# A change to a kernel

A Trainium2 kernel in Tile. Each change is traced through the code before it is run; then its result is given, and at the end why.

## The inputs

From the reference program:

~~~python
D_MODEL = 1024
BATCH = 1
SEQ = 512
DEPTH = 2
GRID_W = 64
CTX_LEN = 256
D_MIX = D_MODEL
POOL_WINDOWS = (2, 4, 8, 16)
D_POOL = D_MIX // 4
POOL_GROUP = D_POOL // len(POOL_WINDOWS)
SWA_HEADS = 4
SWA_KV_HEADS = 2
SWA_HEAD_DIM = 64
SWA_WINDOW = 128
BLOCK = 128
MLA_HEADS = 4
MLA_NOPE = 64
MLA_ROPE = 32
MLA_V = 64
MLA_Q_RANK = 256
MLA_KV_RANK = 128
SGU_HEADS = 4
SGU_WIDTH = D_MIX // 4
SGU_HEAD_DIM = SGU_WIDTH // SGU_HEADS
SGU_CHUNK = 128
D_FF = 4 * D_MODEL
ROPE_BASE = 10000.0
DN_ALPHA = (2 * DEPTH) ** 0.25
DN_BETA = (8 * DEPTH) ** -0.25
N_MOD = 6
EPS = 1e-6
W_POOL = D_POOL
W_SWA_Q = SWA_HEADS * SWA_HEAD_DIM
W_MLA_CQ = MLA_Q_RANK
W_SGU = 2 * SGU_WIDTH
W_SWA_KV = SWA_KV_HEADS * SWA_HEAD_DIM
W_MLA_CKV = MLA_KV_RANK
W_MLA_KR = MLA_ROPE
C_POOL = 0
C_SWA_Q = C_POOL + W_POOL
C_MLA_CQ = C_SWA_Q + W_SWA_Q
C_SGU = C_MLA_CQ + W_MLA_CQ
C_KV = C_SGU + W_SGU
C_SWA_K = C_KV
C_SWA_V = C_SWA_K + W_SWA_KV
C_MLA_CKV = C_SWA_V + W_SWA_KV
F32 = jnp.float32
def setup_inputs(seed: int = 0) -> dict:
    key = jax.random.key(seed)
    ks = jax.random.split(key, 32)
    L, D = DEPTH, D_MODEL
    def nrm(i, shape, s):
        return jax.random.normal(ks[i], shape, F32) * s
    gate_offset = jnp.repeat(jnp.array([0., 0., 1., 0., 0., 1.], F32), D)
    return {
        'x': nrm(0, (BATCH, SEQ, D), 1.0),
        'c': nrm(1, (BATCH, D), 1.0),
        'ctx': nrm(2, (BATCH, CTX_LEN, D), 1.0),
        'c_ctx': nrm(3, (D,), 1.0),
        'w_ada': nrm(4, (L, D, N_MOD * D), 0.25 * D ** -0.5),
        'b_ada': nrm(5, (L, N_MOD * D), 0.02) + gate_offset,
        'w_in': nrm(6, (L, D, D_IN), D ** -0.5),
        'pool_w': nrm(7, (L, len(POOL_WINDOWS), POOL_GROUP, POOL_GROUP), POOL_GROUP ** -0.5),
        'pool_scale': 1.0 + nrm(8, (L, D_POOL), 0.1),
        'swa_sink': nrm(9, (L, SWA_HEADS), 0.5),
        'mla_q_norm': 1.0 + nrm(10, (L, MLA_Q_RANK), 0.02),
        'mla_w_uq': nrm(11, (L, MLA_Q_RANK, MLA_HEADS * (MLA_NOPE + MLA_ROPE)), MLA_Q_RANK ** -0.5),
        'mla_kv_norm': 1.0 + nrm(12, (L, MLA_KV_RANK), 0.02),
        'mla_w_ukv': nrm(13, (L, MLA_KV_RANK, MLA_HEADS * (MLA_NOPE + MLA_V)), MLA_KV_RANK ** -0.5),
        'sgu_norm_g': 1.0 + nrm(14, (L, SGU_WIDTH), 0.02),
        'sgu_norm_b': nrm(15, (L, SGU_WIDTH), 0.02),
        'sgu_w': nrm(16, (L, SGU_HEADS, SGU_CHUNK, SGU_CHUNK), SGU_CHUNK ** -0.5),
        'sgu_b': 1.0 + nrm(17, (L, SGU_HEADS, SGU_CHUNK), 0.02),
        'w_out': nrm(18, (L, D_MIX, D), D_MIX ** -0.5 * DN_BETA),
        'ln1_g': 1.0 + nrm(19, (L, D), 0.02),
        'ln1_b': nrm(20, (L, D), 0.02),
        'w_ff1': nrm(21, (L, D, D_FF), D ** -0.5),
        'w_ff2': nrm(22, (L, D_FF, D), D_FF ** -0.5 * DN_BETA),
        'ln2_g': 1.0 + nrm(23, (L, D), 0.02),
        'ln2_b': nrm(24, (L, D), 0.02),
    }
def setup_inputs(seed=0):
    import zlib
    import numpy as np
    out = dict(_drawn_inputs(seed))
    spreads = {}
    factors = {'ctx': 3.365,
     'swa_sink': 35.816,
     'mla_q_norm': 8.0,
     'mla_kv_norm': 8.0,
     'sgu_norm_g': 8.0,
     'sgu_norm_b': 8.0,
     'sgu_b': 8.0}
    for name, (base, spread) in spreads.items():
        noise = np.random.default_rng([zlib.crc32(name.encode()), seed]).standard_normal(out[name].shape)
        drawn = base * np.exp(spread * noise) if base else spread * noise
        out[name] = __import__('jax').numpy.asarray(drawn.astype(out[name].dtype))
    for name, factor in factors.items():
        out[name] = (out[name] * factor).astype(out[name].dtype)
    return out
~~~

## The kernel

This version passes the check below. Parts that the changes do not touch are left out, as marked.

~~~python
import math
from contextlib import ExitStack
import numpy as np
import concourse.bass as bass
import concourse.tile as tile
from concourse import mybir
from concourse.masks import make_identity
F32 = mybir.dt.float32
F32R = mybir.dt.float32r
AF = mybir.ActivationFunctionType
ALU = mybir.AluOpType
AX = mybir.AxisListType
PSUM = bass.MemoryType.PSUM
DRAM = bass.MemoryType.DRAM
D = 1024
NL = 512
NC = 256
LT = NL // 128
CT = NC // 128
KT = D // 128
DEPTH = 2
DFF = 4096
EPS = 1e-6
ALPHA = (2 * DEPTH) ** 0.25
NEG = -1.0e30
SWA_SHUF = [i ^ 16 for i in range(32)]
MLA_SHUF = [i ^ 8 for i in range(32)]
N_RAW = 4
N_W = 8
N_Z = 16
N_T = 6
def _noSync():
    return mybir.DependencyInfo(mybir.DependencyClass.NoSync, mybir.DependencyReason.DATA)
class Trunk:
    def __init__(self, tc, ctx, A, out, dbg=None, stop=None):
        self.tc = tc
        self.nc = tc.nc
        self.A = A
        self.out = out
        self.dbg = dbg or {}
        self.n = 0
        e = ctx.enter_context
        self.pc = e(tc.tile_pool(name="pc", bufs=1))
        self.px = e(tc.tile_pool(name="px", bufs=6))
        self.pg = e(tc.tile_pool(name="pg", bufs=4))
        self.ph = e(tc.tile_pool(name="ph", bufs=16))
        self.pr = e(tc.tile_pool(name="pr", bufs=N_RAW))
        self.pw = e(tc.tile_pool(name="pw", bufs=N_W))
        self.pz = e(tc.tile_pool(name="pz", bufs=N_Z))
        self.pt = e(tc.tile_pool(name="pt", bufs=N_T))
        self.ps = e(tc.tile_pool(name="ps", bufs=4))
        self.pd = e(tc.tile_pool(name="pd", bufs=1, space=DRAM))
        self.pa = e(tc.tile_pool(name="pa", bufs=3, space=PSUM))
        self.pf = e(tc.tile_pool(name="pf", bufs=1, space=PSUM))
        self.p2 = e(tc.tile_pool(name="p2", bufs=2, space=PSUM))
    def nm(self, s):
        self.n += 1
        return f"{s}_{self.n}"
    def const(self, shape, dt, name):
        return self.pc.tile(shape, dt, name=name, tag=name)
    def X(self, shape, name):
        return self.px.tile(shape, F32, name=self.nm(name), tag="X")
    def G(self, shape, name):
        return self.pg.tile(shape, F32, name=self.nm(name), tag="G")
    def HL(self, name):
        return self.ph.tile([128, NL], F32R, name=self.nm(name), tag="HL")
    def HC(self, name):
        return self.ph.tile([128, NC], F32R, name=self.nm(name), tag="HC")
    def Z(self, name, dt=F32R):
        return self.pz.tile([128, NL + NC], dt, name=self.nm(name), tag="Z")
    def T(self, name, w=NL):
        return self.pt.tile([128, w], F32, name=self.nm(name), tag="T")
    def S1(self, name, w=1):
        return self.ps.tile([128, w], F32, name=self.nm(name), tag=name)
    def PA(self, name):
        return self.pa.tile([128, 512], F32, name=self.nm(name), tag="A")
    def PF(self, name):
        return self.pf.tile([128, 512], F32, name=self.nm(name), tag="F")
    def P2(self, name):
        return self.p2.tile([128, 1024], F32, name=self.nm(name), tag="S")
    def after(self, inst, prev):
        self.tc.add_manual_dep(inst.ins, prev.ins.name, _noSync(), reason="order")
    def mm(self, out, lhsT, rhs, start, stop):
        return self.nc.tensor.matmul(out, lhsT, rhs, start=start, stop=stop)
    def mm3(self, out, a, b, start, stop):
        i = self.mm(out, a[0], b[0], start, False)
        self.mm(out, a[0], b[1], False, False)
        self.last_mm = self.mm(out, a[1], b[0], False, stop)
        return i
    def split(self, hi, lo, src, scale=None):
        nc = self.nc
        if scale is None:
            nc.scalar.activation(out=hi, in_=src, func=AF.Copy)
            nc.vector.tensor_tensor(out=lo, in0=src, in1=hi.bitcast(F32), op=ALU.subtract)
        else:
            nc.scalar.activation(out=hi, in_=src, func=AF.Copy, scale=scale)
            nc.vector.scalar_tensor_tensor(
                out=lo, in0=src, scalar=scale, in1=hi.bitcast(F32), op0=ALU.mult, op1=ALU.subtract
            )
    def load_w(self, pieces, shape, name, gate=None):
        nc = self.nc
        raw = self.pr.tile(shape, F32, name=self.nm("raw" + name), tag="raw")
        for sl, src in pieces:
            nc.sync.dma_start(out=raw[sl], in_=src)
        hi = self.pw.tile(shape, F32R, name=self.nm("hi" + name), tag="W")
        lo = self.pw.tile(shape, F32R, name=self.nm("lo" + name), tag="W")
        i = nc.scalar.activation(out=hi, in_=raw, func=AF.Copy)
        if gate is not None:
            self.after(i, gate)
        nc.vector.tensor_tensor(out=lo, in0=raw, in1=hi.bitcast(F32), op=ALU.subtract)
        return hi, lo
    def rstd(self, out, var, scale=1.0):
        nc = self.nc
        v = self.S1("rv")
        nc.vector.tensor_scalar(out=v, in0=var, scalar1=scale, scalar2=EPS, op0=ALU.mult, op1=ALU.add)
        nc.gpsimd.tensor_tensor(out=out, in0=v, in1=self.mhalf, op=ALU.pow)
    def stats(self, src, chunks):
        nc = self.nc
        st = self.S1("bst", 6 * chunks)
        for i in range(chunks):
            nc.vector.bn_stats(out=st[:, 6 * i:6 * i + 6], in_=src(i))
        mv = self.S1("bmv", 2)
        nc.vector.bn_aggr(out=mv, in_=st)
        rs = self.S1("brs")
        self.rstd(rs, mv[:, 1:2])
        return mv[:, 0:1], rs
    def tr(self, out, in_, ident=None):
        return self.nc.tensor.transpose(out, in_, self.ident if ident is None else ident)
    def dump(self, name, ap):
        if name in self.dbg:
            self.nc.sync.dma_start(out=self.dbg[name], in_=ap)
    def setup(self):
# ... lines 133 to 145 left out
        nc.gpsimd.tensor_tensor(out=ncc.rearrange(f2), in0=ebase, in1=ncc.rearrange(f2), op=ALU.pow)
        nc.vector.tensor_scalar(out=ncc, in0=ncc, scalar1=1.0, scalar2=None, op0=ALU.add)
        nc.vector.reciprocal(out=ncc, in_=ncc)
        nc.vector.tensor_tensor(out=cc, in0=cc, in1=ncc, op=ALU.mult)
# ... lines 150 to 154 left out
    def setup_late(self):
        nc, A = self.nc, self.A
        self.identR = self.const([128, 128], F32R, "identR")
        nc.vector.tensor_copy(out=self.identR, in_=self.ident)
        mk = self.T("mk", 384)
        nc.sync.dma_start(out=mk, in_=A["mask"])
        self.mask = self.const([128, 384], F32R, "maskR")
        nc.vector.tensor_copy(out=self.mask, in_=mk)
    def ada(self, l, g, parts=((0, 1, 2, 3),)):
# ... lines 164 to 166 left out
        bt = self.pc.tile([128, 4, 128], F32, name=self.nm("badab"), tag="bada")
# ... lines 168 to 171 left out
        a = self.pc.tile([128, 4, 128], F32, name=self.nm("adaA"), tag="adaA", bufs=2)
        for part in parts:
            ps = self.PF("ada")
            for i, q in enumerate(part):
                c0 = 2048 * g + 512 * q
                for u in range(4):
                    wt = self.pr.tile([128, 2, 512], F32, name=self.nm("wada"), tag="raw")
                    nc.sync.dma_start(out=wt, in_=w[:, 2 * u:2 * u + 2, c0:c0 + 512])
                    for k in range(2):
                        for j in range(4):
                            self.mm(
                                ps[32 * j:32 * j + 32, 128 * i:128 * i + 128],
                                self.sc[:, 2 * u + k, :, :].rearrange("p b r -> p (b r)"),
# ... lines 185 to 191 left out
            nc.vector.tensor_tensor(
                out=a[:, sl, :], in0=ps[:, :128 * n].rearrange("p (q x) -> p q x", x=128), in1=bt[:, sl, :],
                op=ALU.add,
            )
        return a
    def ada_cols(self, a, name, plus_one, parts=((0, 1, 2, 3),)):
        nc = self.nc
        mc = self.pc.tile([128, 16, 2], F32, name=self.nm(name), tag=name, bufs=2)
        for part in parts:
            pt = self.PA("adaT")
            for i, q in enumerate(part):
                self.tr(pt[:, 128 * i:128 * i + 128], a[:, q, :])
                nc.vector.tensor_scalar(
                    out=mc[:, 4 * q:4 * q + 4, :],
                    in0=pt[:, 128 * i:128 * i + 128].rearrange("p (b r) -> p b r", r=32)[:, :, 0:32:16],
                    scalar1=1.0 if q // 2 in plus_one else 0.0, scalar2=None, op0=ALU.add,
                )
        return mc
    def gate_rows(self, a, half, streams):
        res = []
        for s in range(streams):
            d = self.pd.tile([1024], F32, name=self.nm("grow"), tag=self.nm("grow"))
            self.nc.sync.dma_start(
                out=d.rearrange("(q j x) -> j q x", q=2, j=4),
                in_=a[16 * s:16 * s + 97:32, 2 * half:2 * half + 2, :],
            )
            res.append(d)
        return res
    def ln_xn(self, x, dst, act=False):
        nc = self.nc
        m, rs = self.stats(lambda i: x[:, 512 * i:512 * i + 512], 2)
        if act:
            nb = self.S1("nmr")
            nc.vector.scalar_tensor_tensor(
                out=nb, in0=m, scalar=-1.0, in1=rs, op0=ALU.mult, op1=ALU.mult
            )
        for lo, hi, d in dst:
            if act:
                nc.scalar.activation(out=d, in_=x[:, lo:hi], func=AF.Identity, scale=rs, bias=nb)
            else:
                nc.vector.tensor_scalar(
                    out=d, in0=x[:, lo:hi], scalar1=m, scalar2=rs, op0=ALU.subtract, op1=ALU.mult
                )
    def affine_ln(self, x, g, b):
        nc = self.nc
        m, rs = self.stats(lambda i: x[:, 512 * i:512 * i + 512], 2)
        nc.vector.scalar_tensor_tensor(out=x, in0=x, scalar=m, in1=g, op0=ALU.subtract, op1=ALU.mult)
        nc.vector.scalar_tensor_tensor(out=x, in0=x, scalar=rs, in1=b, op0=ALU.mult, op1=ALU.add)
    def modT(self, xn, t0, t1, shift, scale, h, kts=range(KT)):
        nc = self.nc
        n = 128 * (t1 - t0)
        for kt in kts:
            pt = self.PA("hT")
            for i in range(t0, t1):
                self.tr(pt[:, 128 * (i - t0):128 * (i - t0) + 128], xn(i, kt))
            hi, lo = (t[:, 128 * t0:128 * t1] for t in h[kt])
            sc, sh = scale(kt), shift(kt)
            full = self.T("hfull")
            nc.scalar.activation(out=hi, in_=pt[:, :n], func=AF.Identity, scale=sc, bias=sh)
            if kt % 3 == 2:
                nc.scalar.activation(out=full[:, :n], in_=pt[:, :n], func=AF.Identity, scale=sc, bias=sh)
            else:
                nc.vector.tensor_scalar(
                    out=full[:, :n], in0=pt[:, :n], scalar1=sc, scalar2=sh, op0=ALU.mult, op1=ALU.add
                )
            nc.vector.tensor_tensor(out=lo, in0=full[:, :n], in1=hi.bitcast(F32), op=ALU.subtract)
    def params(self, l):
        nc, A = self.nc, self.A
        dq = nc.scalar.dma_start
        P = {}
        def t(shape, name):
            return self.pc.tile(shape, F32, name=self.nm(name), tag=name)
        P["gq"] = t([128, 2], "gq")
        dq(out=P["gq"], in_=A["mla_q_norm"][l].rearrange("(k p) -> p k", p=128))
        nc.vector.tensor_scalar(
            out=P["gq"], in0=P["gq"], scalar1=96.0 ** -0.5, scalar2=None, op0=ALU.mult
        )
        P["gkv"] = t([128, 1], "gkv")
        dq(out=P["gkv"], in_=A["mla_kv_norm"][l].rearrange("(p o) -> p o", o=1))
        P["psc"] = t([128, 2], "psc")
        dq(out=P["psc"], in_=A["pool_scale"][l].rearrange("(k p) -> p k", p=128))
        P["sink"] = t([128, 4], "sink")
# ... lines 274 to 278 left out
        for h in range(4):
            r = 64 * (h % 2)
            dq(out=P["bs"][r:r + 64, h // 2, :], in_=A["sgu_b"][l, h].partition_broadcast(64))
        P["pw"] = t([128, 2, 128], "pw")
        nc.vector.memset(P["pw"], 0.0)
        for g in range(4):
            r = 64 * (g % 2)
            dq(out=P["pw"][r:r + 64, g // 2, r:r + 64], in_=A["pool_w"][l, g])
        P["swa_t"] = self.G([128, 2, 512], "swat")
        dq(out=P["swa_t"], in_=A["rope"][0])
# ... lines 289 to 291 left out
    def rope(self, x, p0, p1, tab, shuf):
        nc = self.nc
        sh = self.T("rsh")
        nc.vector.stream_shuffle(sh[p0:p1, :NL], x[p0:p1, :NL], shuf)
        nc.vector.tensor_tensor(out=sh[p0:p1, :NL], in0=sh[p0:p1, :NL], in1=tab[p0:p1, 1, :], op=ALU.mult)
        nc.vector.tensor_tensor(out=x[p0:p1, :NL], in0=x[p0:p1, :NL], in1=tab[p0:p1, 0, :], op=ALU.mult)
        nc.vector.tensor_tensor(out=x[p0:p1, :NL], in0=x[p0:p1, :NL], in1=sh[p0:p1, :NL], op=ALU.add)
    def proj_T(self, l, hL, hC, c0, nf, evict, ctx_too, name):
        A = self.A
        w = A["w_in"][l].rearrange("(k p) n -> p k n", p=128)
        ku = 8 // nf
        big = self.P2(name)
        pl = [big[:, 512 * f:512 * f + 512] for f in range(nf)]
        if ctx_too and nf == 1:
            pc = [big[:, 512:512 + NC]]
        elif ctx_too:
            pc = [self.PA(name)[:, :NC] for _ in range(nf)]
        for u in range(nf):
            W = self.load_w(
                [((slice(None),), w[:, ku * u:ku * u + ku, c0:c0 + 128 * nf])], [128, ku, 128 * nf], name
            )
            for f in range(nf):
                st = [[W[i][:, k, 128 * f:128 * f + 128] for i in range(2)] for k in range(ku)]
                for k in range(ku):
                    kt = ku * u + k
                    self.mm3(pl[f], st[k], hL[kt], kt == 0, kt == 7)
                if ctx_too:
                    for k in range(ku):
                        kt = ku * u + k
                        self.mm3(pc[f], st[k], hC[kt], kt == 0, kt == 7)
        for f in range(nf):
            evict(f, pl[f], pc[f] if ctx_too else None)
    def proj_tok(self, l, tiles, cols, ku, evict, name):
        A = self.A
# ... lines 326 to 333 left out
        while k0 < 8:
            kn = min(ku, 8 - k0)
            pieces, o = [], 0
            for a, b in cols:
                pieces.append(((slice(None), slice(None), slice(o, o + b - a)), w[:, k0:k0 + kn, a:b]))
                o += b - a
            W = self.load_w(pieces, [128, kn, n], name)
            for (h, i), ps in zip(tiles, outs):
                for k in range(kn):
                    kt = k0 + k
                    s = [h[kt][j][:, 128 * i:128 * i + 128] for j in range(2)]
                    self.mm3(ps, s, [W[j][:, k, :] for j in range(2)], kt == 0, kt == 7)
            k0 += kn
        for j, ps in enumerate(outs):
            evict(j, ps)
    def softmax(self, S, lo, hi, keep):
        nc = self.nc
        nm = self.S1("nmax")
        nc.vector.tensor_reduce(out=nm, in_=S[:, lo:hi], axis=AX.X, op=ALU.max, negate=True)
        self.np = getattr(self, "np", 0) + 1
        if self.np % 3:
            p = self.pw.tile([128, 1024], F32, name=self.nm("p"), tag="W")
# ... lines 356 to 358 left out
        self.last_exp = nc.scalar.activation(
            out=p[:, :hi - lo], in_=S[:, lo:hi], func=AF.Exp, bias=nm, accum_out=den
        )
        rec = self.S1("rec")
# ... lines 363 to 367 left out
    def probs_T(self, p, nb):
        nc = self.nc
        pT = self.T("pT", 768)
        for b0 in range(0, nb, 4):
            b1 = min(nb, b0 + 4)
            ps = self.PA("pT")
            for b in range(b0, b1):
                self.tr(ps[:, 128 * (b - b0):128 * (b - b0) + 128], p[:, 128 * b:128 * b + 128])
            o, i = pT[:, 128 * b0:128 * b1], ps[:, :128 * (b1 - b0)]
            self.flip = getattr(self, "flip", 0) + 1
# ... lines 378 to 382 left out
    def pv(self, O, pTs, vs, q0):
        nb = len(vs[0])
        for b in range(nb):
            for j in range(2):
                self.last_pv = self.mm(
                    O[64 * j:64 * j + 64, q0:q0 + 128], vs[j][b], pTs[j][:, 128 * b:128 * b + 128],
                    b == 0, b == nb - 1,
                )
    def mixers(self, l, P, hL, hC):
        nc, A = self.nc, self.A
        full = l == 0
        tl = [(hL, i) for i in range(LT)]
        tcx = [(hC, i) for i in range(CT)]
        yL, yC = [None] * KT, [None] * KT
        CQ = [self.X([128, 4, 256], "cqL"), self.X([128, 2, 256], "cqC") if full else None]
        VG = [self.G([128, 4, 256], "vgL"), self.G([128, 2, 256], "vgC") if full else None]
        junk = self.const_junk()
        def ev_b(j, ps):
# ... lines 401 to 409 left out
            m, r = self.stats(lambda _: v, 1)
            nc.vector.tensor_scalar(out=v, in0=v, scalar1=m, scalar2=r, op0=ALU.subtract, op1=ALU.mult)
            nc.gpsimd.tensor_tensor(out=v, in0=v, in1=P["sgb"][:, 0, :], op=ALU.mult)
            nc.gpsimd.tensor_tensor(out=v, in0=v, in1=P["sgb"][:, 1, :], op=ALU.add)
        self.proj_tok(l, tl + (tcx if full else []), [(512, 768), (1024, 1280)], 2, ev_b, "wb")
        U = [self.Z("u", F32) for _ in range(2)]
        def ev_u(f, pl, pc):
            nc.scalar.activation(out=U[f][:, :NL], in_=pl, func=AF.Gelu)
            if full:
                nc.scalar.activation(out=U[f][:, NL:], in_=pc, func=AF.Gelu)
        self.proj_T(l, hL, hC, 768, 2, ev_u, full, "wu")
        V = self.X([128, 6, 128], "v")
        CKV = self.X([128, 6, 160], "ckv")
        def ev_a(j, ps):
            nc.scalar.activation(out=V[:, j, :], in_=ps[:, 0:128], func=AF.Copy)
            ss, rs = self.S1("ssk"), self.S1("rsk")
            nc.scalar.activation(out=junk[:, :128], in_=ps[:, 128:256], func=AF.Square, accum_out=ss)
            self.rstd(rs, ss, 1.0 / 128)
            nc.vector.tensor_copy(out=CKV[:, j, 128:160], in_=ps[:, 256:288])
            nc.vector.tensor_scalar(
                out=CKV[:, j, 0:128], in0=ps[:, 128:256], scalar1=rs, scalar2=None, op0=ALU.mult
            )
        self.proj_tok(l, tl + tcx, [(1408, 1696)], 3, ev_a, "wa")
        KH = [self.Z("kh") for _ in range(2)]
        KL = [self.Z("kl") for _ in range(2)]
        def k_split(src, g, a, b):
            r = 64 * g
            o = 64 - r
            nc.scalar.activation(out=KH[g][r:r + 64, a:b], in_=src[r:r + 64], func=AF.Copy)
            nc.scalar.activation(out=KH[g][o:o + 64, a:b], in_=src[r:r + 64], func=AF.Copy)
            for d in (r, o):
                nc.vector.tensor_tensor(
                    out=KL[g][d:d + 64, a:b], in0=src[r:r + 64],
                    in1=KH[g][r:r + 64, a:b].bitcast(F32), op=ALU.subtract,
                )
        def ev_k(f, pl, pc):
            kf = self.T("kf")
            nc.scalar.activation(out=kf, in_=pl, func=AF.Copy)
            self.rope(kf, 0, 128, P["swa_t"], SWA_SHUF)
            for g in range(2):
                k_split(kf, g, 0, NL)
                k_split(pc, g, NL, NL + NC)
        self.proj_T(l, hL, hC, 1280, 1, ev_k, True, "wk")
        QS = [self.Z("qs") for _ in range(4)]
        def q_split(src, h, a, b, scale):
            r = 64 * (h % 2)
            o = 64 - r
            hi = QS[h][r:r + 64, a:b]
            nc.scalar.activation(out=hi, in_=src[r:r + 64], func=AF.Copy, scale=scale)
            nc.vector.scalar_tensor_tensor(
                out=QS[h][o:o + 64, a:b], in0=src[r:r + 64], scalar=scale, in1=hi.bitcast(F32),
                op0=ALU.mult, op1=ALU.subtract,
            )
        def ev_q(f, pl, pc):
            qf = self.T("qf")
            nc.scalar.activation(out=qf, in_=pl, func=AF.Copy)
            self.rope(qf, 0, 128, P["swa_t"], SWA_SHUF)
            for j in range(2):
                q_split(qf, 2 * f + j, 0, NL, 0.125)
                if full:
                    q_split(pc, 2 * f + j, NL, NL + NC, 0.125)
        self.proj_T(l, hL, hC, 256, 2, ev_q, full, "wq")
        self.pool(l, P, hL, hC, yL, yC, full)
        self.sgu(l, P, U, VG, yL, yC, full)
        cqT = [(self.Z("cqh"), self.Z("cql")) for _ in range(2)]
        for k in range(2):
            for s, nt, c0 in ((0, LT, 0), (1, CT, NL)) if full else ((0, LT, 0),):
                pt = self.PA("cqT")
                for i in range(nt):
                    self.tr(pt[:, 128 * i:128 * i + 128], CQ[s][:, i, 128 * k:128 * k + 128])
                n = 128 * nt
                self.split(cqT[k][0][:, c0:c0 + n], cqT[k][1][:, c0:c0 + n], pt[:, :n], P["gq"][:, k:k + 1])
        ckT = (self.Z("ckh"), self.Z("ckl"))
        krf = self.T("krf", 768)
        for i0, nt, c0 in ((0, LT, 0), (LT, CT, NL)):
            n = 128 * nt
            pt = self.PA("ckT")
            for i in range(nt):
                self.tr(pt[:, 128 * i:128 * i + 128], CKV[:, i0 + i, 0:128])
            self.split(ckT[0][:, c0:c0 + n], ckT[1][:, c0:c0 + n], pt[:, :n], P["gkv"])
            pk = self.PA("krT")
            for i in range(nt):
                self.tr(pk[0:96, 128 * i:128 * i + 128], CKV[:, i0 + i, 64:160])
            nc.vector.tensor_copy(out=krf[64:96, c0:c0 + n], in_=pk[64:96, :n])
        self.rope(krf, 64, 96, P["mla_t"], MLA_SHUF)
        Wq = self.load_w(
            [((slice(None),), A["mla_w_uq"][l].rearrange("(k p) n -> p k n", p=128))], [128, 2, 384], "uq"
        )
        Wk = self.load_w([((slice(None),), A["mla_w_ukv"][l])], [128, 512], "ukv")
        VM = [self.X([128, 4, 256], "vmL"), self.X([128, 2, 256], "vmC")]
        wv = [Wk[j].rearrange("p (h c) -> p h c", c=128)[:, :, 64:128] for j in range(2)]
        for j in range(6):
            pv = self.PA("vm")
            c = 128 * j
            self.mm3(pv[:, 0:256], [ckT[0][:, c:c + 128], ckT[1][:, c:c + 128]], wv, True, True)
            dst = VM[0][:, j, :] if j < 4 else VM[1][:, j - 4, :]
            if j % 2:
# ... lines 507 to 509 left out
        def mla_prep(h, gate):
            QH, QL = self.Z("qh"), self.Z("ql")
# ... lines 512 to 514 left out
            for k in range(2):
# ... lines 516 to 519 left out
                first = first or i
            if gate is not None:
                self.after(first, gate)
            qf = self.T("mqf")
            nc.scalar.activation(out=qf[0:96, :], in_=pq[0:96, :], func=AF.Copy)
            self.rope(qf, 64, 96, P["mla_t"], MLA_SHUF)
            self.split(QH[0:96, :NL], QL[0:96, :NL], qf[0:96, :])
            if full:
                pq = self.PA("uqc")
                for k in range(2):
                    self.mm3(
                        pq[0:96, :NC], [Wq[j][:, k, 96 * h:96 * h + 96] for j in range(2)],
                        [cqT[k][j][:, NL:] for j in range(2)], k == 0, k == 1,
                    )
                self.split(QH[0:96, NL:], QL[0:96, NL:], pq[0:96, :NC])
            for a, b in ((0, NL), (NL, NL + NC)):
                pk = self.PA("uk")
                self.mm3(
                    pk[0:64, :b - a], [Wk[j][:, 128 * h:128 * h + 64] for j in range(2)],
                    [ckT[j][:, a:b] for j in range(2)], True, True,
                )
                self.split(Kh[0:64, a:b], Kl[0:64, a:b], pk[0:64, :b - a])
            self.split(Kh[64:96, :], Kl[64:96, :], krf[64:96, :])
            return (QH, QL), (Kh, Kl)
        first_qk = [None]
        def out_pair(O, n, ft, stream):
            if stream == 0:
                hi, lo = self.HL("yh"), self.HL("yl")
                yL[ft] = (hi, lo)
            else:
                hi, lo = self.HC("yh"), self.HC("yl")
                yC[ft] = (hi, lo)
            self.split(hi, lo, O[:, :n])
        def swa_pair(g):
            sc = P["sink"]
            O = self.PA("oswa")
            for i in range(LT):
                pTs = []
                k0, k1 = max(0, i - 1), min(LT, i + 2)
                nb = k1 - k0
                m0 = 128 * (k0 - (i - 1))
                w = 128 * nb
                for j in range(2):
                    h = 2 * g + j
                    S = self.P2("s")
                    a = 512 - w
                    q = QS[h][:, 128 * i:128 * i + 128]
                    f = self.mm(S[:, a:512], self.identR, self.mask[:, m0:m0 + w], True, False)
                    first_qk[0] = first_qk[0] or f
                    self.mm(S[:, a:512], q, KH[g][:, 128 * k0:128 * k1], False, False)
                    self.mm(S[:, a:512], q, KL[g][:, 128 * k0:128 * k1], False, True)
                    self.mm(S[:, 512:768], q, KH[g][:, NL:], True, False)
                    self.mm(S[:, 512:768], q, KL[g][:, NL:], False, True)
                    nc.vector.tensor_copy(out=S[:, 768:769], in_=sc[:, h:h + 1])
                    p = self.softmax(S, a, 769, w + 256)
                    pTs.append(self.probs_T(p, nb + 2))
                vs = [V[:, b, 64 * g:64 * g + 64] for b in list(range(k0, k1)) + [4, 5]]
                self.pv(O, pTs, [vs, vs], 128 * i)
            out_pair(O, NL, 2 + g, 0)
            if full:
                O = self.PA("oswc")
                for i in range(CT):
                    pTs = []
                    for j in range(2):
                        h = 2 * g + j
                        S = self.P2("sc")
                        q = QS[h][:, NL + 128 * i:NL + 128 * i + 128]
                        self.mm(S[:, 0:256], q, KH[g][:, NL:], True, False)
                        self.mm(S[:, 0:256], q, KL[g][:, NL:], False, True)
                        nc.vector.tensor_copy(out=S[:, 256:257], in_=sc[:, h:h + 1])
                        p = self.softmax(S, 0, 257, 256)
                        pTs.append(self.probs_T(p, 2))
                    vs = [V[:, b, 64 * g:64 * g + 64] for b in (4, 5)]
                    self.pv(O, pTs, [vs, vs], 128 * i)
                out_pair(O, NC, 2 + g, 1)
        def mla_pair(pr, QK):
            O = self.PA("omla")
            for i in range(LT):
                pTs, vs = [], []
                for j in range(2):
                    h = 2 * pr + j
                    (q, k) = QK[j]
                    S = self.P2("sm")
                    qs = [t[0:96, 128 * i:128 * i + 128] for t in q]
                    f = self.mm3(S[:, 0:512], qs, [t[0:96, :NL] for t in k], True, True)
                    first_qk[0] = first_qk[0] or f
                    self.mm3(S[:, 512:768], qs, [t[0:96, NL:] for t in k], True, True)
                    p = self.softmax(S, 0, 768, 768)
                    pTs.append(self.probs_T(p, 6))
                    vs.append(
                        [VM[0][:, b, 64 * h:64 * h + 64] for b in range(4)]
                        + [VM[1][:, b, 64 * h:64 * h + 64] for b in range(2)]
                    )
                self.pv(O, pTs, vs, 128 * i)
            out_pair(O, NL, 4 + pr, 0)
            if full:
                O = self.PA("omlc")
                for i in range(CT):
                    pTs, vs = [], []
                    for j in range(2):
                        h = 2 * pr + j
                        (q, k) = QK[j]
                        S = self.P2("smc")
                        qs = [t[0:96, NL + 128 * i:NL + 128 * i + 128] for t in q]
                        self.mm3(S[:, 0:256], qs, [t[0:96, NL:] for t in k], True, True)
                        p = self.softmax(S, 0, 256, 256)
                        pTs.append(self.probs_T(p, 2))
                        vs.append([VM[1][:, b, 64 * h:64 * h + 64] for b in range(2)])
                    self.pv(O, pTs, vs, 128 * i)
                out_pair(O, NC, 4 + pr, 1)
        swa_pair(0)
        first_qk[0] = None
        swa_pair(1)
        g1 = first_qk[0]
        QK0 = [mla_prep(h, g1) for h in (0, 1)]
        first_qk[0] = None
        mla_pair(0, QK0)
        g2 = first_qk[0]
        QK1 = [mla_prep(h, g2) for h in (2, 3)]
        mla_pair(1, QK1)
        return yL, yC
    def const_junk(self):
        if not hasattr(self, "_junk"):
            self._junk = self.const([128, 256], F32, "junk")
        return self._junk
    def pool(self, l, P, hL, hC, yL, yC, full):
        nc, A = self.nc, self.A
        eng = nc.gpsimd
        def ev(f, pl, pc):
            for stream, ps, n, c0 in ((0, pl, NL, 0), (1, pc, NC, NL)):
                if ps is None:
                    continue
                xp = self.pt.tile([128, NL + 16], F32, name=self.nm("xp"), tag="T")
                nc.vector.memset(xp[:, 0:8], 0.0)
                nc.vector.memset(xp[:, 8 + n:16 + n], 0.0)
                x = xp[:, 8:8 + n]
                nc.scalar.activation(out=x, in_=ps, func=AF.Copy)
                rc = self.T("rc")
                nc.scalar.dma_start(out=rc[:, :n], in_=A["rcnt"][f, :, c0:c0 + n])
                tt = eng.tensor_tensor
                a = self.pt.tile([128, NL + 16], F32, name=self.nm("pa"), tag="T")
                b = self.pt.tile([128, NL + 16], F32, name=self.nm("pb"), tag="T")
                e = 8 + n
                if f == 0:
                    tt(out=a[:, 7:e + 1], in0=xp[:, 6:e], in1=xp[:, 7:e + 1], op=ALU.add)
                    tt(out=a[64:128, 8:e], in0=a[64:128, 7:e - 1], in1=a[64:128, 9:e + 1], op=ALU.add) if False else None
                    tt(out=b[0:64, 8:e], in0=a[0:64, 8:e], in1=rc[0:64, :n], op=ALU.mult)
                    tt(out=b[64:128, 8:e], in0=a[64:128, 7:e - 1], in1=a[64:128, 9:e + 1], op=ALU.add)
                    tt(out=b[64:128, 8:e], in0=b[64:128, 8:e], in1=rc[64:128, :n], op=ALU.mult)
                else:
                    tt(out=a[:, 1:e + 7], in0=xp[:, 0:e + 6], in1=xp[:, 1:e + 7], op=ALU.add)
                    tt(out=b[:, 2:e + 6], in0=a[:, 1:e + 5], in1=a[:, 3:e + 7], op=ALU.add)
                    tt(out=a[:, 4:e + 4], in0=b[:, 2:e + 2], in1=b[:, 6:e + 6], op=ALU.add)
                    tt(out=b[0:64, 8:e], in0=a[0:64, 8:e], in1=rc[0:64, :n], op=ALU.mult)
                    tt(out=b[64:128, 8:e], in0=a[64:128, 4:e - 4], in1=a[64:128, 12:e + 4], op=ALU.add)
                    tt(out=b[64:128, 8:e], in0=b[64:128, 8:e], in1=rc[64:128, :n], op=ALU.mult)
                tt(out=b[:, 8:e], in0=b[:, 8:e], in1=x, op=ALU.subtract)
                pp = self.PA("pl")
                self.mm(pp[:, :n], P["pw"][:, f, :], b[:, 8:e], True, True)
                if stream == 0:
                    y = (self.HL("yh"), self.HL("yl"))
                    yL[f] = y
                else:
                    y = (self.HC("yh"), self.HC("yl"))
                    yC[f] = y
                self.split(y[0], y[1], pp[:, :n], P["psc"][:, f:f + 1])
        self.proj_T(l, hL, hC, 0, 2, ev, full, "wp")
    def sgu(self, l, P, U, VG, yL, yC, full):
        nc, A = self.nc, self.A
        ws = self.T("ws")
        nc.scalar.dma_start(
            out=ws.rearrange("p (h q) -> p h q", h=4), in_=A["sgu_w"][l].rearrange("h p q -> p h q")
        )
        pt = self.PA("wsT")
        for h in range(4):
            self.tr(pt[:, 128 * h:128 * h + 128], ws[:, 128 * h:128 * h + 128])
        wT = self.T("wsT")
        nc.vector.tensor_copy(out=wT, in_=pt)
        for stream, nt in ((0, LT), (1, CT)) if full else ((0, LT),):
            n = 128 * nt
            for f in range(2):
                ps = self.PA("mix")
                for i in range(nt):
                    for j in range(2):
                        h = 2 * f + j
                        self.mm(
                            ps[64 * j:64 * j + 64, 128 * i:128 * i + 128], VG[stream][:, i, 64 * h:64 * h + 64],
                            wT[:, 128 * h:128 * h + 128], True, True,
                        )
                t = self.T("mx")
                c0 = 0 if stream == 0 else NL
                nc.vector.tensor_tensor(
                    out=t[:, :n].rearrange("p (c q) -> p c q", q=128),
                    in0=ps[:, :n].rearrange("p (c q) -> p c q", q=128),
                    in1=P["bs"][:, f, :].unsqueeze(1).to_broadcast([128, nt, 128]), op=ALU.add,
                )
                nc.vector.tensor_tensor(out=t[:, :n], in0=t[:, :n], in1=U[f][:, c0:c0 + n], op=ALU.mult)
                if stream == 0:
                    y = (self.HL("yh"), self.HL("yl"))
                    yL[6 + f] = y
                else:
                    y = (self.HC("yh"), self.HC("yl"))
                    yC[6 + f] = y
                self.split(y[0], y[1], t[:, :n])
    def out_proj(self, l, yL, yC, x, xc, gl, gc, gate_inst):
        nc, A = self.nc, self.A
        w = A["w_out"][l].rearrange("(k p) n -> p k n", p=128)
        order = [6, 0, 2, 4]
        for n in range(2):
# ... lines 729 to 732 left out
            ]
            tiles = [(yL, i, x[i], gl) for i in range(LT)]
            if xc is not None:
                tiles += [(yC, i, xc[i], gc) for i in range(CT)]
            for y, i, xt, g in tiles:
                ps = self.PA("wo")
# ... lines 739 to 745 left out
                if n == 0:
                    self.after(first, gate_inst)
                t = self.T("wot")
                sl = slice(512 * n, 512 * n + 512)
                nc.vector.tensor_tensor(out=t, in0=ps, in1=g[:, sl], op=ALU.mult)
                nc.vector.scalar_tensor_tensor(
                    out=xt[:, sl], in0=xt[:, sl], scalar=ALPHA, in1=t, op0=ALU.mult, op1=ALU.add
                )
    def ffn(self, l, hL, hC, x, xc, gl, gc, done):
# ... lines 755 to 757 left out
        NCH = DFF // 512
        full = hC is not None
        def ff1(c):
            fs = []
            for f in range(4 * c, 4 * c + 4):
                W = self.load_w([((slice(None),), w1[:, :, 128 * f:128 * f + 128])], [128, 8, 128], "w1")
                ps = self.P2("ff1")
                Wk = [[W[j][:, k, :] for j in range(2)] for k in range(KT)]
                r = self.T("relu", 768)
                n = NL + NC if full else NL
                if c == 0:
                    parts = [(ps[:, 0:256], hL, 0), (ps[:, 512:768], hL, 256)]
                    views = [(r[:, :NL].rearrange("p (b x) -> p b x", b=2),
                              ps.rearrange("p (b x) -> p b x", b=2)[:, :, 0:256])]
                    if full:
                        pc = self.PA("ff1c")[:, :NC]
                        parts.append((pc, hC, 0))
                        views.append((r[:, NL:n], pc))
                else:
                    parts = [(ps[:, :NL], hL, 0)] + ([(ps[:, NL:n], hC, 0)] if full else [])
                    views = [(r[:, :n], ps[:, :n])]
                for o, h, t0 in parts:
                    t1 = t0 + o.shape[-1]
                    for k in range(KT):
                        self.mm3(o, Wk[k], [t[:, t0:t1] for t in h[k]], k == 0, k == 7)
                for o, i in views:
                    nc.scalar.activation(out=o, in_=i, func=AF.Relu)
# ... lines 785 to 787 left out
                nc.vector.tensor_tensor(
                    out=lo[:, :n], in0=r[:, :n], in1=hi[:, :n].bitcast(F32), op=ALU.subtract
                )
                fs.append((hi, lo))
            return fs
        tiles = [(128 * i, x[i], gl) for i in range(LT)]
        if full:
            tiles += [(NL + 128 * i, xc[i], gc) for i in range(CT)]
        def ff2_w(c, n):
            return [
                self.load_w(
                    [((slice(None),), w2[:, 4 * c + 2 * u:4 * c + 2 * u + 2, 512 * n:512 * n + 512])],
                    [128, 2, 512], "w2",
                )
                for u in range(2)
            ]
        def ff2_tile(fs, Ws, n, tile_):
            t0, xt, g = tile_
            sl = slice(512 * n, 512 * n + 512)
            ps = self.PA("ff2")
            for u in range(2):
                for k in range(2):
                    s = [fs[2 * u + k][j][:, t0:t0 + 128] for j in range(2)]
                    self.mm3(ps, s, [Ws[u][j][:, k, :] for j in range(2)], u == 0 and k == 0,
                             u == 1 and k == 1)
            t = self.T("fft")
            nc.vector.tensor_tensor(out=t, in0=ps, in1=g[:, sl], op=ALU.mult)
            nc.vector.tensor_tensor(out=xt[:, sl], in0=xt[:, sl], in1=t, op=ALU.add)
        def ff2(c, fs):
            if c < NCH - 1:
                for n in range(2):
                    Ws = ff2_w(c, n)
                    for tl in tiles:
                        ff2_tile(fs, Ws, n, tl)
            else:
                Ws = [ff2_w(c, n) for n in range(2)]
                for j, tl in enumerate(tiles):
                    for n in range(2):
                        ff2_tile(fs, Ws[n], n, tl)
                    done(j)
# ... lines 828 to 832 left out
    def bcast_rows(self, src, name):
        t = self.G([128, 1024], name)
        i = self.nc.scalar.dma_start(out=t, in_=src.partition_broadcast(128))
        self.tc.keep_in_program_order(i)
        return t
    def run(self):
# ... lines 839 to 849 left out
        xs = self.pd.tile([NL, D], F32, name="xs")
        for t in x + xc:
            self.ln_xn(t, [(0, 1024, t)])
        def col(m, b, s):
            return lambda kt: m[:, b + kt, s:s + 1]
        def hl():
            return [(self.HL("hh"), self.HL("hl")) for _ in range(KT)]
        def hc():
            return [(self.HC("hh"), self.HC("hl")) for _ in range(KT)]
        hL, hC = hl(), hc()
        for kts in (range(0, 4), range(4, 8)):
            self.modT(lambda i, kt: x[i][:, 128 * kt:128 * kt + 128], 0, LT, col(mc[0], 0, 0),
                      col(mc[0], 8, 0), hL, kts)
        self.modT(lambda i, kt: xc[i][:, 128 * kt:128 * kt + 128], 0, CT, col(mc[0], 0, 1),
                  col(mc[0], 8, 1), hC)
        self.setup_late()
        for l in range(DEPTH):
            last = l == DEPTH - 1
            P = self.params(l)
            yL, yC = self.mixers(l, P, hL, hC)
            gate_inst = self.last_pv
            ns = 1 if last else 2
            a1 = self.ada(l, 1)
            mc[1] = self.ada_cols(a1, "mc1", ())
# ... lines 874 to 876 left out
            gr2 = self.gate_rows(a2, 1, ns)
            if not last:
                mc0 = self.ada_cols(self.ada(l + 1, 0), "mc0", (1,))
            x = [self.X([128, 1024], "x") for _ in range(LT)]
# ... lines 881 to 884 left out
            xc = None
            if not last:
                xc = [self.X([128, 1024], "xc") for _ in range(CT)]
                for i in range(CT):
# ... lines 889 to 894 left out
            def norm1(t):
                self.affine_ln(t, g1, b1)
                a, b = self.T("xn"), self.T("xn")
                self.ln_xn(t, [(0, 512, a), (512, 1024, b)], True)
                nc.gpsimd.tensor_scalar(out=t, in0=t, scalar1=ALPHA, scalar2=1.0, op0=ALU.mult, op1=ALU.mult)
                return a, b
# ... lines 901 to 948 left out
def _mask():
    i = np.arange(128)[:, None]
    j = np.arange(128)[None, :]
    m = np.zeros((128, 384), np.float32)
    m[:, 0:128] = np.where(j >= i, 0.0, NEG)
    m[:, 256:384] = np.where(j <= i, 0.0, NEG)
    return m
def _rcnt():
    out = np.zeros((2, 128, NL + NC), np.float32)
    for f in range(2):
        for g in range(2):
            w = (2, 4, 8, 16)[2 * f + g]
            for n, c0 in ((NL, 0), (NC, NL)):
                t = np.arange(n)
                cnt = np.clip(t + w // 2, 0, n) - np.clip(t - w // 2, 0, n)
                out[f, 64 * g:64 * g + 64, c0:c0 + n] = (1.0 / cnt.astype(np.float32))[None]
    return out
_INS = ['x', 'c', 'ctx', 'c_ctx', 'w_ada', 'b_ada', 'w_in', 'pool_w', 'pool_scale', 'swa_sink',
        'mla_q_norm', 'mla_w_uq', 'mla_kv_norm', 'mla_w_ukv', 'sgu_norm_g', 'sgu_norm_b',
        'sgu_w', 'sgu_b', 'w_out', 'ln1_g', 'ln1_b', 'w_ff1', 'w_ff2', 'ln2_g', 'ln2_b']
def kernel(**inputs):
# ... lines 970 to 977 left out
    for name, a in data.items():
        arrays[f"in_{name}"] = a
        A[name] = nc.dram_tensor(f"in_{name}", a.shape, mybir.dt.from_np(a.dtype), kind="ExternalInput").ap()
    out = nc.dram_tensor("out_0", (NL, D), F32, kind="ExternalOutput").ap()
# ... lines 982 to 987 left out
~~~

## The check

Each version is built for the chip and then run in the instruction-level simulator with its race detector on. The run must end, and the outputs must be finite and agree with the reference within bounds. A version can fail by a data race, a semaphore race, a deadlock, NaN or inf, wrong values, a read of memory that it has not written, or a refusal by the build. The simulator fills memory that was never written with NaN and refuses most reads of bytes that still belong to an earlier tile. Tile gives a tile its slot at its first write; tiles of one tag take their slots in the order in which the code first writes them, while other ready work may be reordered; a deadlock over slots is found when the kernel is built.

## Change 1, to the kernel above

~~~diff
--- before.py
+++ after.py
@@ -242,8 +242,12 @@
         n = 128 * (t1 - t0)
         for kt in kts:
             pt = self.PA("hT")
-            for i in range(t0, t1):
-                self.tr(pt[:, 128 * (i - t0):128 * (i - t0) + 128], xn(i, kt))
+            last = None
+            for i in reversed(range(t0, t1)):
+                j = self.tr(pt[:, 128 * (i - t0):128 * (i - t0) + 128], xn(i, kt))
+                if last is not None:
+                    self.after(j, last)
+                last = j
             hi, lo = (t[:, 128 * t0:128 * t1] for t in h[kt])
             sc, sh = scale(kt), shift(kt)
             full = self.T("hfull")
@@ -469,7 +473,7 @@
                 if full:
                     q_split(pc, 2 * f + j, NL, NL + NC, 0.125)
         self.proj_T(l, hL, hC, 256, 2, ev_q, full, "wq")
-        self.pool(l, P, hL, hC, yL, yC, full)
+        pool_finish = self.pool(l, P, hL, hC, yL, yC, full)
         self.sgu(l, P, U, VG, yL, yC, full)
         cqT = [(self.Z("cqh"), self.Z("cql")) for _ in range(2)]
         for k in range(2):
@@ -628,6 +632,7 @@
                     self.pv(O, pTs, vs, 128 * i)
                 out_pair(O, NC, 4 + pr, 1)
         swa_pair(0)
+        pool_finish()
         first_qk[0] = None
         swa_pair(1)
         g1 = first_qk[0]
@@ -645,6 +650,7 @@
     def pool(self, l, P, hL, hC, yL, yC, full):
         nc, A = self.nc, self.A
         eng = nc.gpsimd
+        jobs = []
         def ev(f, pl, pc):
             for stream, ps, n, c0 in ((0, pl, NL, 0), (1, pc, NC, NL)):
                 if ps is None:
@@ -662,7 +668,6 @@
                 e = 8 + n
                 if f == 0:
                     tt(out=a[:, 7:e + 1], in0=xp[:, 6:e], in1=xp[:, 7:e + 1], op=ALU.add)
-                    tt(out=a[64:128, 8:e], in0=a[64:128, 7:e - 1], in1=a[64:128, 9:e + 1], op=ALU.add) if False else None
                     tt(out=b[0:64, 8:e], in0=a[0:64, 8:e], in1=rc[0:64, :n], op=ALU.mult)
                     tt(out=b[64:128, 8:e], in0=a[64:128, 7:e - 1], in1=a[64:128, 9:e + 1], op=ALU.add)
                     tt(out=b[64:128, 8:e], in0=b[64:128, 8:e], in1=rc[64:128, :n], op=ALU.mult)
@@ -674,6 +679,11 @@
                     tt(out=b[64:128, 8:e], in0=a[64:128, 4:e - 4], in1=a[64:128, 12:e + 4], op=ALU.add)
                     tt(out=b[64:128, 8:e], in0=b[64:128, 8:e], in1=rc[64:128, :n], op=ALU.mult)
                 tt(out=b[:, 8:e], in0=b[:, 8:e], in1=x, op=ALU.subtract)
+                jobs.append((f, stream, n, b))
+        self.proj_T(l, hL, hC, 0, 2, ev, full, "wp")
+        def finish():
+            for f, stream, n, b in jobs:
+                e = 8 + n
                 pp = self.PA("pl")
                 self.mm(pp[:, :n], P["pw"][:, f, :], b[:, 8:e], True, True)
                 if stream == 0:
@@ -683,7 +693,7 @@
                     y = (self.HC("yh"), self.HC("yl"))
                     yC[f] = y
                 self.split(y[0], y[1], pp[:, :n], P["psc"][:, f:f + 1])
-        self.proj_T(l, hL, hC, 0, 2, ev, full, "wp")
+        return finish
     def sgu(self, l, P, U, VG, yL, yC, full):
         nc, A = self.nc, self.A
         ws = self.T("ws")
~~~

### Trace

1. The diff, hunk by hunk.
   - Hunk 1 (`modT`): the transposes into one `PA("hT")` bank now run from `t1 - 1` down to `t0`, chained by `self.after`. Tag `A`, one bank each.
   - Hunk 2 (`mixers`): `pool_finish` keeps the return value of `self.pool(...)`.
   - Hunk 3: `pool_finish()` is called after `swa_pair(0)`.
   - Hunk 4 (`pool`): `jobs = []`.
   - Hunk 5: the dead line with `if False else None` is removed.
   - Hunk 6: each trip of `ev` appends `(f, stream, n, b)`, where `b` is a tile of tag `T`. `proj_T` moves up. The matmul into `PA("pl")`, the `HL`/`HC` tiles and the split move into `finish`.
   - Hunk 7: `return finish`.

2. Hunk 1, layer 0, `t0 = 0`, `t1 = 4`. The trips are i = 3, 2, 1, 0, writing columns 384, 256, 128, 0 of the bank, 128 columns each. The readers take `pt[:, :n]` with n = 512, so all columns are written first. Could the reversed order break the has_written state? Each transpose writes its own columns and nothing accumulates in this bank. The Trainium skill, on PSUM, says four 128×128 transposes packed in one bank are fine for that reason. The values are unchanged.

3. Can the added edges form a cycle? `after(j, last)` makes j follow the one just traced, and `last` resets to `None` for each kt, so edges point only backward in program order. For the two calls printed, the inputs are `x[i]` and `xc[i]`, written by `ln_xn` beforehand. Other callers of `modT` are in left-out lines of `run` and are not judged.

4. Hunk 5: the removed expression evaluates to `None` and never called `tt`, because a conditional expression skips the unchosen branch. Nothing is lost.

5. Hunk 6, lifetimes. `self.pt` has `bufs=N_T`, and `N_T = 6`. Each trip of `ev` takes four tiles of tag `T`: `xp`, `rc`, `a`, `b`. Their first writes come in that order: the memset of `xp`, the DMA into `rc`, the first `tt` into `a`, then `b`.
   A tile is released only after all its accessors. For `b` these now include `self.mm(pp[:, :n], P["pw"][:, f, :], b[:, 8:e], True, True)` in `finish`, traced after `swa_pair(0)`. Previously that matmul sat in the same trip.

6. How many trips are there? In layer 0, `full = l == 0` is true, so `pc` is not `None`; `proj_T` calls `evict` for f = 0 and 1, each with streams 0 and 1. The jobs are (0,0), (0,1), (1,0), (1,1), four in all.

7. The slots, run by hand, with every earlier `T` tile assumed released (the kindest case).
   - Job (0,0): `xp`, `rc`, `a`, `b0` take 4 of 6. After the subtract, `xp`, `rc`, `a` go free; `b0` stays. Held 1, free 5.
   - Job (0,1): four more, total 5. Afterwards `b0`, `b1` stay. Free 4.
   - Job (1,0): four more, total 6, which just fits. Afterwards `b0`, `b1`, `b2` stay. Free 3.
   - Job (1,1): `xp`, `rc`, `a` take the last 3. `b3` needs a slot for `tt(out=b[:, 2:e + 6], in0=a[:, 1:e + 5], ...)` and none is free.

8. Question: can one of job (1,1)'s own tiles be released before `b3` is first written? `xp` is read as `x` by the last subtract, which reads and writes `b3`. `rc` is read by the multiply that writes `b[0:64, 8:e]`, after `b3` has been written. `a` is the input of the very instruction that first writes `b3`, and is rewritten from `b` next. All three outlive the first write of `b3`, so none can give its slot.

9. Question: can the scheduler run the `finish` matmul of `b0` early, since other ready work may be reordered? Its output `pp` is a tile of tag `A`, and tiles of one tag are first written in code order. `sgu` is called between `pool` and `finish`, and takes `pt = self.PA("wsT")`, first written by transposes of `ws`. `ws = self.T("ws")` is a tag `T` tile whose first write comes after `b3`'s. So `pl` follows `wsT`, `wsT` needs `ws`, `ws` comes after `b3`, and `b3` needs a slot held by `b0`, `b1` or `b2`, whose release needs a `pl` matmul. The circle is closed.
   `swa_pair(0)` also stands before `finish` and needs tag `T` tiles `pT`. It points the same way, though part of `probs_T` is left out; the circle does not need it.

10. Does any other tag give a way round? The slot size of `T` is the maximum of its tiles and does not change the count of six. `b` is allocated from `self.pt` with `tag="T"` and no `bufs` override. No copy of `b` into another tile is made before `jobs.append`, so the held slot really is a `T` slot.

11. Layer 1, for completeness: `pc` is `None`, two jobs only. `b0` and `b1` leave four slots in principle. The fault belongs to layer 0, which is traced first.

12. The remaining places. `pp[:, :n]` with n = 512 or 256 fits one bank. `yL[f]` and `yC[f]` are set by `finish` before `mixers` returns, so `out_proj` would find them. `e = 8 + n` is recomputed inside `finish`, and the loop unpacks `f, stream, n, b`, so no stale closure value is used. The split's operands are unchanged. None of these alters the finding.

13. Weighing: the only fault is the slot circle on tag `T` in layer 0. It holds on every schedule, because it rests on the fixed first-write order of tags `T` and `A` and on six slots against seven live tiles. It should be met when the kernel is built, before any value is computed. The forecast is a deadlock.

Verdict before the run: it deadlocks (chance of passing: 3 in 100).

### Result

The version deadlocked.

~~~text
DeadlockException: Deadlock detected!
Tile pw_1706_8747 (needed by I-8748, InstMemset from kernel.py::287) is waiting for a slot of tag 'pw' of pool 'pc' (bufs=1); all of that tag's slots are held by pw_125_551.
Tile gq_1700_8730 (needed by I-8731, InstDMACopy from kernel.py::269) is waiting for a slot of tag 'gq' of pool 'pc' (bufs=1); all of that tag's slots are held by gq_119_534.
Tile gkv_1701_8733 (needed by I-8734, InstDMACopy from kernel.py::274) is waiting for a slot of tag 'gkv' of pool 'pc' (bufs=1); all of that tag's slots are held by gkv_120_537.
Tile psc_1702_8735 (needed by I-8736, InstDMACopy from kernel.py::276) is waiting for a slot of tag 'psc' of pool 'pc' (bufs=1); all of that tag's slots are held by psc_121_539.
Tile sink_1703_8737 (needed by I-8738, InstDMACopy from kernel.py::278) is waiting for a slot of tag 'sink' of pool 'pc' (bufs=1); all of that tag's slots are held by sink_122_541.
Tile bs_1705_8742 (needed by I-8743, InstDMACopy from kernel.py::285) is waiting for a slot of tag 'bs' of pool 'pc' (bufs=1); all of that tag's slots are held by bs_124_546.
Tile pb_285_1581 (needed by I-1583, InstTensorTensor from kernel.py::676) is waiting for a slot of tag 'T' of pool 'pt' (bufs=6); all of that tag's slots are held by pa_284_1580, pb_273_1540, pb_277_1553, pb_281_1566, rc_283_1578, xp_282_1574.
Tile s_389_1951 (needed by I-1952, InstMatmult from kernel.py::84) is waiting for a slot of tag 'S' of pool 'p2' (bufs=2); all of that tag's slots are held by s_374_1894, s_382_1929.
Tile p_376_1903 (needed by I-1905, InstActivation from kernel.py::363) is waiting for a slot of tag 'G' of pool 'pg' (bufs=4); all of that tag's slots are held by mlat_127_559, p_352_1818, vgC_131_564, vgL_130_563.
Tile adaA_822_3625 (needed by I-3787, InstTensorTensor from kernel.py::192) is waiting for a slot of tag 'adaA' of pool 'pc' (bufs=2); all of that tag's slots are held by adaA_772_3261, adaA_797_3443.
[cut]
~~~

## Trying a fix

Step 7 found it: `pb_285_1581` waits at line 676 for tag `T`, whose six slots hold `pb_273`, `pb_277`, `pb_281` and `xp_282`, `rc_283`, `pa_284`. The deferred results need storage outside `T`; two `Z` tiles suffice without more SBUF. The message is cut.

~~~diff
--- before.py
+++ after.py
@@ -653,4 +653,5 @@
         jobs = []
         def ev(f, pl, pc):
+            d = self.Z("pd", F32)
             for stream, ps, n, c0 in ((0, pl, NL, 0), (1, pc, NC, NL)):
                 if ps is None:
@@ -679,12 +680,11 @@
                     tt(out=b[64:128, 8:e], in0=a[64:128, 4:e - 4], in1=a[64:128, 12:e + 4], op=ALU.add)
                     tt(out=b[64:128, 8:e], in0=b[64:128, 8:e], in1=rc[64:128, :n], op=ALU.mult)
-                tt(out=b[:, 8:e], in0=b[:, 8:e], in1=x, op=ALU.subtract)
-                jobs.append((f, stream, n, b))
+                tt(out=d[:, c0:c0 + n], in0=b[:, 8:e], in1=x, op=ALU.subtract)
+                jobs.append((f, stream, n, d[:, c0:c0 + n]))
         self.proj_T(l, hL, hC, 0, 2, ev, full, "wp")
         def finish():
             for f, stream, n, b in jobs:
-                e = 8 + n
                 pp = self.PA("pl")
-                self.mm(pp[:, :n], P["pw"][:, f, :], b[:, 8:e], True, True)
+                self.mm(pp[:, :n], P["pw"][:, f, :], b, True, True)
                 if stream == 0:
                     y = (self.HL("yh"), self.HL("yl"))
~~~

Every `T` tile of a pool trip is now released by the last subtract. The risk moves to tag `Z`: `KH`, `KL`, `QS` hold 8, the pool results 2 and `U` 2. `sgu` frees `U`, then `cqT` and `ckT` add 6, exactly 16 of `N_Z = 16`. `finish` frees two before `mla_prep`. The fit has no spare slot, and left-out lines could hold another, but a pass is likely. Chance of passing: 87 in 100.

The patched version passed the check.

The run confirms that the slot circle on `T` is gone and that the patched kernel builds and gives right values. It does not report how full `Z` was, so 16 of 16 once `sgu` frees `U` remains a count from the printed lines. The patched version was not run on a chip. The patch cures the fault and keeps all of change 1. It gives up slack: two `Z` slots stay held across `swa_pair(0)`, so by the printed lines the two `ckT` tiles wait for `U`.

## Why change 1 failed

From the code, `self.pt` has six slots; a tile keeps its slot until its last access, for `b` the reader in `finish`. If a later first write of the same tag needs that slot, and the reader can only run after that write, the slot is never freed. With a slot to spare, as in step 11 for layer 1, the same deferral is harmless.

In the kernel before change 1 the matmul that reads `b` stood in the same trip of `ev`, ahead of the next trip's tiles and of `ws`, so each `b` was freed without waiting for a later `T` tile.

On a chip. The build stops while the instructions are being ordered, so no program exists and nothing reaches a chip.

The trace in hindsight. The forecast was right, by the real cause. Step 7 decided it with its count of the slots. Steps 8 and 9 hold too: they closed the ways out through the newer tiles and through an early `finish` matmul. Step 3 leaves the `modT` calls in unprinted lines of `run` open; step 9 mentions the partly unprinted `probs_T` but does not rest on it. The result settles the doubt over early release. The deadlock does not test the reversed transposes of step 2; the patched version keeps them and passed, though no run tested that hunk alone.

To carry over. When a change defers the last reader of a tile made in a loop, count the kept tiles plus those of the next trip against the tag's `bufs`, on the layer with the most trips, and do the same for the tiles that later code takes before the reader. Then check whether the deferred reader must itself follow a first write in that same tag.
